# Transformer trunk: conditioned norms, rotary grouped attention, pooling mixer, feed-forward layers

A Trainium2 kernel in raw Bass, and a series of changes to it. Each change is traced through the code, then its result is given.

The kernel programs every engine by hand inside one `nc.Block()`, and semaphores alone order the engines. The printed slices fix the sizes: D = 1024 (FT = 8, NWO = 4), TT = 8, KT = 10, HD = 64, so `BLKS` has 26 blocks. SP loads weight units, Pool splits each into a high and a low part (`hi_step`, `w_split`), and PE multiplies the parts into eight PSUM banks, with ACT and the Vector engine emptying them. The conditioning rows are cut into `ada` units: from unit 8 up to `U_FA`, Pool or the Vector engine makes each weighted sum (`acc_pool`, `acc_dve`), and PE adds it over partitions into bank 7, raising `ada_sum` once per unit in ascending order. Attention, the output projection in 16 groups and the later layers follow, with each bank or buffer handed on by a counted wait.

## The inputs

The reference program's inputs, by name, type and shape:

~~~text
x: float32 [1, 1024, 1024]
c: float32 [1, 1024]
ctx: float32 [1, 256, 1024]
c_ctx: float32 [1024]
ada_w: float32 [2, 1024, 6144]
ada_b: float32 [2, 6144]
norm_w: float32 [2, 2, 1024]
attn_wqkv: float32 [1, 1024, 1536]
attn_q_gain: float32 [1, 64]
attn_k_gain: float32 [1, 64]
attn_wo: float32 [1, 1024, 1024]
pool_w: float32 [1, 4, 256, 256]
pool_b: float32 [1, 1024]
pool_scale: float32 [1, 1024]
sgu_w_in: float32 [0, 1024, 2048]
sgu_v_gain: float32 [0, 1024]
sgu_w_s: float32 [0, 8, 128, 128]
sgu_b_s: float32 [0, 8, 128]
sgu_w_out: float32 [0, 1024, 1024]
ffn_w_up: float32 [2, 1024, 5632]
ffn_conv_w: float32 [2, 3, 5632]
ffn_conv_b: float32 [2, 5632]
ffn_w_down: float32 [2, 2816, 1024]
final_norm: float32 [1024]
~~~

## The kernel

This version passes the check below. Parts that the changes do not touch are left out, as marked.

~~~python
import concourse.bass as bass
from concourse import mybir
from contextlib import ExitStack
def hybrid_trunk(nc, x, c, ctx, c_ctx, ada_w, ada_b, norm_w, wqkv, q_gain, k_gain, wo,
                 pool_w, pool_b, pool_scale, w_up, conv_w, conv_b, w_down, final_norm,
                 rope_cos, rope_sin, pool_edge, out):
    fp32 = mybir.dt.float32
    fp32r = mybir.dt.float32r
    ALU = mybir.AluOpType
    ACT = mybir.ActivationFunctionType
    AX = mybir.AxisListType
    P = 128
    NT, D = x.shape[1], x.shape[2]
    NC = ctx.shape[1]
    TT, CT, FT = NT // P, NC // P, D // P
    KT = TT + CT
    NK = KT * P
    HD = q_gain.shape[1]
    NH = wo.shape[1] // HD
    NKV = (wqkv.shape[2] // HD - NH) // 2
    GQ = NH // NKV
    HALF = 512
    FH = w_down.shape[1]
    HT = FH // P
    NI = HT // 2
    UC = 256
    MT = 6 * FT
    NU = 6 * D // UC
    EPS = 1e-6
    SCALE = float(HD) ** -0.5
    WINDOWS = (2, 4, 8, 16)
    PAD = WINDOWS[-1] // 2
    VW = 2 * HD + 2
    U_K, U_V, U_Q, U_WO = 0, 1, 2, 6
    NQU = NH * HD // UC
    NWO = D // UC
    U_F0 = U_WO + NWO
    U_POOL = U_F0 + 3 * NI
    U_F1 = U_POOL + 1
    KB = 1024
    base = (nc.sbuf_base + 63) // 64 * 64
    es = ExitStack()
    with es:
        def at(name, shape, off, dt=fp32):
            return nc.alloc_sbuf_tensor_at(name, shape, dt, offset=base + int(off))
        def sem(name):
            return es.enter_context(nc.semaphore(name))
# ... lines 48 to 81 left out
        PW = NT + 2 * PAD
# ... lines 83 to 89 left out
        SQ = [sq_a, sq_y, sq_b, sq_y]
        S_BANK = [4, 0, 4, 0]
# ... lines 92 to 105 left out
        def small(name, cols, dt=fp32):
            t = at(name, [P, cols], off[0], dt)
            off[0] += (4 * cols + 31) // 32 * 32
            return t
        NCONV = 4 * 2 * HT
        cst = small("cst", 2 * MT + 7 * FT + NCONV)
        C_NW, C_PB, C_PS, C_FN, C_CV = 2 * MT, 2 * MT + 4 * FT, 2 * MT + 5 * FT, 2 * MT + 6 * FT, 2 * MT + 7 * FT
        CV_W = [C_CV, C_CV + 2 * HT, C_CV + 4 * HT]
        CV_B = C_CV + 6 * HT
# ... lines 115 to 134 left out
        ps = es.enter_context(nc.psum_tensor("ps", [P, 8, HALF], fp32))
        def wide(b, n=2):
            return ps[:, b:b + n, :].rearrange("p a b -> p (a b)")
        rows_in = sem("rows_in"); c_in = sem("c_in"); gain_in = sem("gain_in"); rope_in = sem("rope_in")
# ... lines 139 to 150 left out
        xt_ready = sem("xt_ready"); t_ready = sem("t_ready"); h_split = sem("h_split")
        blk = sem("blk"); kq_out = sem("kq_out"); ssq_ready = sem("ssq_ready"); kq_std = sem("kq_std")
        roped = sem("roped"); v_hi_ready = sem("v_hi_ready"); v_out = sem("v_out"); tab_ready = sem("tab_ready")
        kT_ready = sem("kT_ready"); k_hi_ready = sem("k_hi_ready"); k_lo_ready = sem("k_lo_ready")
        qT_ready = sem("qT_ready"); q_hi_ready = sem("q_hi_ready"); q_lo_ready = sem("q_lo_ready")
        mx_ps = sem("mx_ps"); mx_red = sem("mx_red"); mneg_ready = sem("mneg_ready")
        mrow_ps = sem("mrow_ps"); mrow_ready = sem("mrow_ready")
        s_ps = sem("s_ps"); p_ready = sem("p_ready"); phi_ready = sem("phi_ready"); plo_ready = sem("plo_ready"); plo2_ready = sem("plo2_ready")
        pv_step = sem("pv_step"); o_copied = sem("o_copied"); o_turned = sem("o_turned"); o_ready = sem("o_ready")
        oT_ps = sem("oT_ps"); oT_hi = sem("oT_hi"); oT_lo = sem("oT_lo")
        xr_ps = sem("xr_ps"); xr_out = sem("xr_out"); wo_ps = sem("wo_ps"); wo_out = sem("wo_out")
        sq_ready = sem("sq_ready"); sq_added = sem("sq_added"); sq_used = sem("sq_used"); ss_std = sem("ss_std"); ss_rstd = sem("ss_rstd")
        bc_ready = sem("bc_ready"); nt_ready = sem("nt_ready"); n_hi = sem("n_hi"); n_lo = sem("n_lo"); n_lo_p = sem("n_lo_p")
# ... lines 164 to 169 left out
        NP_ = TT // 2
        BLKS = [(U_K, p) for p in range(NP_ + 1)] + [(U_V, p) for p in range(NP_ + 1)] \
            + [(U_Q + u, p) for u in range(NQU) for p in range(NP_)]
        KQ = [b for b, (u, _) in enumerate(BLKS) if u != U_V]
        VB = [b for b, (u, _) in enumerate(BLKS) if u == U_V]
        EARLY = 2 * D // UC
        NQA = D // UC * 2
        U_WA = EARLY + NQA
        U_FA = 2 * NU - 2 * (NI - 1)
        NWA = U_FA - U_WA
        NA1 = U_FA - NU
        ADA_AT = {2 + 3 * i: EARLY + i for i in range(NQA)}
        NG = NWO * 4
        POOL_ADA = range(EARLY, U_WA + 8, 2)
        DVE_ADA = [u for u in range(EARLY, U_FA) if u not in POOL_ADA]
        NE = EARLY // 2
        ada_e = ada_e + [ada_raw[1]]
        WO_ADA = {g: [u] for g, u in zip((0, 1, 3, 5, 7, 8, 9, 10, 11), [u for u in DVE_ADA if u >= U_WA])}
        def acc_of(u):
            sem_, units = (acc_pool, POOL_ADA) if u in POOL_ADA else (acc_dve, DVE_ADA)
            return sem_, NE + len([v for v in units if v <= u])
        def acc_at(u):
            if u < U_WA:
                return acc[u % 2], (u - 2 if u >= EARLY + 2 else None)
            k = u - U_WA
            return acc_w[k % 6], (u - 6 if k >= 6 else None)
        SLOT = [u % 2 for u in range(U_F0)] + ([0, 1] + [0, 2, 1] * (NI - 1) + [2]) + [1] + ([0, 1] + [0, 2, 1] * (NI - 1) + [2])
        NUNITS = len(SLOT)
        def nth(u):
            same = [v for v in range(u + 1) if SLOT[v] == SLOT[u]]
            return len(same), (same[-2] if len(same) > 1 else None)
        def cols_of(w, c0):
            return w[:, c0:c0 + UC].rearrange("(t p) n -> p t n", p=P)
# ... lines 203 to 221 left out
            if v == 3 * NI - 1:
                return dn_ps, 2 * FT * NI * (l + 1)
            i, kind = (0, 2 * v) if v < 2 else ((v + 1) // 3, (v + 1) % 3)
            assert kind != 1
            return up_ps, 4 * NI * l + 4 * i + kind + 2
        TURN_AT = {0: range(FT + 3, 2 * FT), 1: range(2 * FT, 2 * FT + 3), 2: range(2 * FT + 3, 3 * FT)}
        MODC_AT = 2 * FT
        SPLIT_AT = {EARLY: 2, EARLY + 2: 3, EARLY + 4: 4, EARLY + 6: 5}
        SPLIT_WO = {U_WA: U_WO + 2, U_WA + 4: U_WO + 3}
        NPA = NE + len(POOL_ADA)
        R2 = [0, 3 * (NI - 1) + 1]
        def raw3(s):
            return raw[s][:, :].rearrange("p (t n) -> p t n", n=UC)
        def hl(s):
            return (w_hi[s][:, :].rearrange("p (t n) -> p t n", n=UC),
                    w_lo[s][:, :].rearrange("p (t n) -> p t n", n=UC))
        def hl_down(s):
            return (w_hi[s][:, :].rearrange("p (t n) -> p t n", n=D),
                    w_lo[s][:, :].rearrange("p (t n) -> p t n", n=D))
        def heads(t):
            return t.rearrange("p a (h d) -> p a h d", d=HD)
        NS = KT
        HS = NS // 2
        NM = 3 * TT
        ROW = TURN_K = NS - 3
        TURN_Q = NS - 2
        LC = 640
        def pieces(s):
            h, e = divmod(s, NS)
            g, k = (h + 1, e + 1) if e < ROW else (h + 2, 0)
            return g, ([3 * k + i for i in range(3)] if g < NH and (e < ROW or e == NS - 1) else [])
        def new_k(s):
            h, e = divmod(s, NS)
            return (h + 2) // GQ if e == TURN_K and h + 2 < NH and (h + 2) % GQ == 0 else None
        HF = FT // 2
        MIX_IN = [f for i in range(HF) for f in (i, HF + i)]
        MIX_OUT = [f for i in range(0, HF, 2) for f in (i, i + 1, HF + i, HF + i + 1)]
        FB = [U_F0, U_F1]
        block = es.enter_context(nc.Block())
        def mix_tiles(e, win, hp, f0, step, done, lo_done, between=()):
            n = [0]
            def link(ins):
                n[0] += 1
                ins.then_inc(step, 1)
                e.wait_ge(step, n[0])
            def lo(i):
                e.wait_ge(n_hi, FT + 2 * i + (1 if f0 == 0 else 2))
                e.tensor_tensor(h_lo[:, f0 + i, :], hp[i % 2][:, PAD:PAD + NT],
                                h_hi[:, f0 + i, :].bitcast(fp32), ALU.subtract).then_inc(lo_done, 1)
            e.wait_ge(dn_out, 2 * FT * NI)
            for t in hp:
                e.memset(t[:, 0:PAD], 0.0).then_inc(pad_ready, 1)
                e.memset(t[:, PAD + NT:PW], 0.0).then_inc(pad_ready, 1)
            for i in range(HF):
# ... lines 276 to 279 left out
                W = WINDOWS[g]
# ... lines 281 to 316 left out
            def ada(u):
                l, v = divmod(u, NU)
                if u < EARLY:
                    sp.dma_start(ada_e[u][:, :, :], ada_w[l][:, v * UC:(v + 1) * UC].rearrange("(p t) n -> p t n", t=FT)
                                 ).then_inc(adae_in[u], 16)
                    return
                if u == EARLY + 1:
                    sp.wait_ge(acc_dve, NE)
                    sp.wait_ge(acc_pool, NE)
                if u >= EARLY + 2:
                    sp.wait_ge(*acc_of(u - 2))
                sp.dma_start(ada_raw[u % 2][:, :, :],
                             ada_w[l][:, v * UC:(v + 1) * UC].rearrange("(p t) n -> p t n", t=FT)
                             ).then_inc(ada_in[u % 2], 16)
            def load(u):
                n_, prev = nth(u)
                if prev is not None:
                    sp.wait_ge(w_split, prev + 1)
                sp.dma_start(raw3(SLOT[u]), unit_src(u)).then_inc(raw_in[SLOT[u]], 16)
# ... lines 336 to 356 left out
            def load_up(l, s, col, n_wait):
                if n_wait is not None:
                    sp.wait_ge(w_split, n_wait)
                sp.dma_start(raw3(s), w_up[l][:, bass.ds(col, UC)].rearrange("(t p) n -> p t n", p=P)
                             ).then_inc(raw_in[s], 16)
# ... lines 362 to 368 left out
            def load_ada(z, col):
                sp.dma_start(raw3(2), ada_w[1][:, bass.ds(col, UC)].rearrange("(p t) n -> p t n", t=FT)
                             ).then_inc(raw_in[2], 16)
# ... lines 372 to 402 left out
        def _(pool):
            chain = [0]
            PER_UNIT = FT + 2
            def split(dst_hi, dst_lo, src, done, k):
                pool.tensor_scalar(dst_hi, src, 1.0, 1.0, ALU.mult, ALU.mult).then_inc(hi_step, 1)
                pool.wait_ge(hi_step, k + 1)
                pool.tensor_tensor(dst_lo, src, dst_hi.bitcast(fp32), ALU.subtract).then_inc(done, 1)
            def split_unit(s, n_raw, last, k):
                pool.wait_ge(raw_in[s], n_raw)
                if last is not None:
                    pool.wait_ge(*last)
                pool.sem_inc(unit_here, 1)
                split(w_hi[s][:, :], w_lo[s][:, :], raw[s][:, :], w_split, k)
            pool.memset(ident[:, :], 0.0).then_inc(id_ready, 1)
            pool.wait_ge(id_ready, 1)
            pool.affine_select(out=ident[:, :], in_=ident[:, :], compare_op=ALU.not_equal, fill=1.0,
                               base=0, pattern=[[-1, P]], channel_multiplier=1).then_inc(id_ready, 1)
            def weigh(w, c0, dst, link, inc):
                for t in range(FT):
                    inc(pool.tensor_scalar(w[:, t, :], w[:, t, :], csil[:, c0 + t:c0 + t + 1], 1.0, ALU.mult, ALU.mult), t)
# ... lines 423 to 426 left out
                return pool.tensor_tensor(dst[:, :], w[:, 0, :], w[:, 1, :], ALU.add)
            def ada(u):
                if u == 1:
                    pool.wait_ge(csil_ready, 1)
                if u >= EARLY:
                    pool.wait_ge(ada_in[u % 2], 16 * ((u - EARLY) // 2 + 1))
                    if acc_at(u)[1] is not None:
                        pool.wait_ge(ada_sum, acc_at(u)[1] + 1)
                else:
                    pool.wait_ge(adae_in[u], 16)
                    pool.wait_ge(acc_dve, u // 2 + 1)
                def inc(ins, t):
                    chain[0] += 1
                    ins.then_inc(pstep, 1)
                    if t == FT - 1:
                        pool.wait_ge(pstep, chain[0])
                weigh(ada_e[u] if u < EARLY else ada_raw[u % 2], FT if u < EARLY else 0,
                      acc_c[u // 2] if u < EARLY else acc_at(u)[0], lambda ins: inc(ins, FT - 1), inc).then_inc(acc_pool, 1)
            def split_next(u):
                n_, prev = nth(u)
                if u == 1:
                    pool.wait_ge(mod_ready, 2)
                split_unit(SLOT[u], 16 * n_, None if prev is None else used(prev), u)
            ada(1)
# ... lines 451 to 454 left out
            for u in range(EARLY, U_WA, 2):
                ada(u)
                if u in SPLIT_AT:
                    split_next(SPLIT_AT[u])
            for u in range(2 + len(SPLIT_AT), U_WO + 2):
                split_next(u)
            for s in range(NH * NS):
                pool.wait_ge(p_ready, s + 1)
                if s >= 3:
                    pool.wait_ge(pv_step, s - 2)
                pool.tensor_scalar(p_hi[s % 3][:, :], p32[s % 2][:, :], 1.0, 1.0, ALU.mult, ALU.mult
                                   ).then_inc(phi_ready, 1)
                pool.wait_ge(phi_ready, s + 1)
                pool.tensor_tensor(p_lo[s % 3][:, LC:], p32[s % 2][:, LC:], p_hi[s % 3][:, LC:].bitcast(fp32),
                                   ALU.subtract).then_inc(plo2_ready, 1)
            for u in [v for v in POOL_ADA if v >= U_WA]:
                ada(u)
                if u in SPLIT_WO:
                    split_next(SPLIT_WO[u])
            split_next(U_F0); split_next(U_F0 + 1)
            def ada_ffn(i, z):
                pool.wait_ge(raw_in[2], i * 48 + (16 * z - 16))
                if z == 0:
                    pool.wait_ge(adaf_out, i)
                pool.sem_inc(unit_here, 1)
                base_ = chain[0]
                m = [0]
                def inc(ins, t):
                    m[0] += 1
                    ins.then_inc(pstep, 1)
                    if t == FT - 1:
                        pool.wait_ge(pstep, i * (2 * PER_UNIT) + ((z - 2) * PER_UNIT + m[0] + base_))
                weigh(raw3(2), 0, acc_f[z], lambda ins: inc(ins, FT - 1), inc).then_inc(acc_pool, 1)
                assert m[0] == PER_UNIT
            def norm_lo(k):
                S_ = mod[k // 2]
                for f in range(1, FT, 2):
                    pool.wait_ge(n_hi, k * FT + f + 1)
                    pool.tensor_scalar(t_buf[f % 4][:, :], t_buf[f % 4][:, :], S_[:, 3 * FT + f:3 * FT + f + 1], 1.0,
                                       ALU.add, ALU.mult).then_inc(nl_step, 1)
                    pool.wait_ge(nl_step, k // 2 * HF + f // 2 + 1)
                    pool.tensor_tensor(h_lo[:, f, :], t_buf[f % 4][:, :], h_hi[:, f, :].bitcast(fp32), ALU.subtract
# ... lines 497 to 516 left out
        def _(act):
# ... lines 518 to 540 left out
            def tok(t):
                return x_tok[:, t, :] if t < TT else c_tok[:, t - TT, :]
            act.wait_ge(cst_init, 2)
            for t in range(KT):
# ... lines 545 to 548 left out
                act.activation(junk[:, :], tok(t), ACT.Square, accum_out=ss[:, t:t + 1]).then_inc(x_sq, 1)
            act.wait_ge(x_sq, KT)
            act.activation(std[:, :], ss[:, :], ACT.Sqrt, bias=eps[:, :], scale=1.0 / D).then_inc(x_sq, 1)
            act.wait_ge(x_rstd, 1)
            for t in range(KT):
                act.activation(tok(t), tok(t), ACT.Copy, scale=rstd[:, t:t + 1]).then_inc(x_scaled, 1)
            for n_ in range(3 * FT):
                f, part = n_ % FT, n_ // FT
                w = HALF if part < 2 else NC
                if n_ % (2 * FT) == 0:
                    act.wait_ge(mod_ready, part // 2 + 1)
                act.wait_ge(xt_ready, n_ + 1)
                if n_ >= 2:
                    act.wait_ge(h_split, n_ - 1)
                A_, S_ = (nA[0], mod[0]) if part < 2 else (nA[1], modc)
                act.activation(t0[n_ % 2][:, 0:w], ps[:, 4 + n_ % 3, 0:w], ACT.Identity,
                               bias=S_[:, f:f + 1], scale=A_[:, f:f + 1]).then_inc(t_ready, 1)
            kq, vb = 0, 0
            for b, (u, p) in enumerate(BLKS):
                act.wait_ge(blk, b + 1)
                src = ps[:, b % 4, :].rearrange("p (a n) -> p a n", a=2)
                if u == U_V:
                    if vb == 0:
                        act.wait_ge(roped, kq)
                    act.activation(v_hl[:, 2 * p:2 * p + 2, :, 0:HD], heads(src), ACT.Copy).then_inc(v_hi_ready, 1)
                    vb += 1
                    continue
                dst = k_tok[:, 2 * p:2 * p + 2, :] if u == U_K else q_tok[:, 2 * p:2 * p + 2, (u - U_Q) * UC:(u - U_Q + 1) * UC]
                act.activation(dst, src, ACT.Copy).then_inc(astep, 1)
                if kq >= 1:
                    act.wait_ge(roped, kq)
                else:
                    act.wait_ge(h_split, 3 * FT)
                act.activation(s1[:, :], ps[:, b % 4, :], ACT.Square).then_inc(kq_out, 1)
                act.wait_ge(ssq_ready, kq + 1)
                act.activation(std[:, 0:8], ss[:, 0:8], ACT.Sqrt, bias=eps[:, :], scale=1.0 / HD).then_inc(kq_std, 1)
                kq += 1
            def k_copy(j):
                act.wait_ge(kT_ready, j + 1)
                if j >= 2:
                    act.wait_ge(s_ps, (j - 1) * GQ * KT)
                act.activation(ka[j % 2][0:HD, :], wide(5, 3)[0:HD, 0:NK], ACT.Copy).then_inc(k_hi_ready, 1)
                act.wait_ge(k_hi_ready, 2 * j + 1)
                act.activation(kb[j % 2][0:HD, :], ka[j % 2][0:HD, :].bitcast(fp32), ACT.Copy).then_inc(k_hi_ready, 1)
            def q_copy(h):
                act.wait_ge(qT_ready, h + 1)
                if h >= 2:
                    act.wait_ge(s_ps, (h - 1) * KT)
                act.activation(qa[h % 2][0:HD, :], wide(6)[0:HD, :], ACT.Copy).then_inc(q_hi_ready, 1)
                act.wait_ge(q_hi_ready, 2 * h + 1)
                act.activation(qa[h % 2][HD:2 * HD, :], qa[h % 2][0:HD, :].bitcast(fp32), ACT.Copy).then_inc(q_hi_ready, 1)
            def mrow(h):
                act.wait_ge(mrow_ps, h + 1)
                act.activation(qb[h % 2][HD:HD + 1, :], wide(6)[0:1, :], ACT.Copy).then_inc(mrow_ready, 1)
            def exps(s):
                act.wait_ge(s_ps, 2 * s + 2)
                if s >= 2:
                    act.wait_ge(plo_ready, s - 1)
                    act.wait_ge(plo2_ready, s - 1)
                b = 2 * (s % 2)
                act.activation(p32[s % 2][:, :], wide(b), ACT.Exp, scale=SCALE).then_inc(p_ready, 1)
            def o_copy(n_):
                act.wait_ge(pv_step, (n_ + 1) * (KT // 2))
                if n_ >= 2:
                    act.wait_ge(o_turned, n_ - 1)
                act.activation(o_t[n_ % 2][0:HD + 1, :], ps[0:HD + 1, 4, :], ACT.Copy).then_inc(o_copied, 1)
            act.wait_ge(roped, len(KQ))
            k_copy(0); q_copy(0); mrow(0)
            exps(0); exps(1)
            q_copy(1)
            for s in range(NH * NS):
                h, e = divmod(s, NS)
                if s % HS == 0 and s > 0:
                    o_copy(s // HS - 1)
# ... lines 623 to 631 left out
            for n_ in range(2 * FT):
                f, hf = n_ // 2, n_ % 2
                act.wait_ge(oT_ps, n_ + 1)
                act.activation(h_hi[:, f, hf * HALF:(hf + 1) * HALF], ps[:, n_ % 4, :], ACT.Copy).then_inc(oT_hi, 1)
            for n_ in range(2 * FT):
                f, hf = n_ % FT, n_ // FT
                act.wait_ge(xr_ps, n_ + 1)
                act.activation(xT[:, f, hf * HALF:(hf + 1) * HALF], ps[:, 4 + n_ % 2, :], ACT.Copy).then_inc(xr_out, 1)
            def square(k, m):
                R = len(SQ[k]) - 1
# ... lines 642 to 645 left out
            def norm_std(k):
                act.wait_ge(sq_used, k + 1)
                act.activation(std[:, 0:TT], ps[:, S_BANK[k], 0:TT], ACT.Sqrt, bias=eps[:, :], scale=1.0 / D).then_inc(ss_std, 1)
            def norm_hi(k, S_, c0):
                for f in range(FT):
                    act.wait_ge(nt_ready, k * FT + f + 1)
                    act.activation(h_hi[:, f, :], t_buf[f % 4][:, :], ACT.Identity,
                                   bias=S_[:, c0 + f:c0 + f + 1]).then_inc(n_hi, 1)
# ... lines 654 to 743 left out
        def _(dve):
            chain = [0]
            def link(ins):
                chain[0] += 1
                ins.then_inc(vstep, 1)
                dve.wait_ge(vstep, chain[0])
# ... lines 750 to 753 left out
            def ada(u):
                if u < EARLY:
                    dve.wait_ge(adae_in[u], 16)
                else:
                    dve.wait_ge(ada_in[u % 2], 16 * ((u - EARLY) // 2 + 1))
                if u == 1:
                    dve.wait_ge(csil_ready, 1)
                if u >= EARLY and acc_at(u)[1] is not None:
                    dve.wait_ge(ada_sum, acc_at(u)[1] + 1)
                dst = acc_x[u // 2] if u < EARLY else acc_at(u)[0]
                src = ada_e[u] if u < EARLY else ada_raw[u % 2]
                for t in range(FT):
                    w, s_ = src[:, t, :], csil[:, t:t + 1]
                    if t == 0:
                        ins = dve.tensor_scalar(dst[:, :], w, s_, None, ALU.mult)
                    else:
                        ins = dve.scalar_tensor_tensor(out=dst[:, :], in0=w, scalar=s_, in1=dst[:, :],
                                                       op0=ALU.mult, op1=ALU.add)
                    if t < FT - 1:
                        link(ins)
                ins.then_inc(acc_dve, 1)
            def norm_gain(dst, w0, scale):
                return dve.scalar_tensor_tensor(out=dst[:, :], in0=scale, scalar=1.0,
                                                in1=cst[:, C_NW + w0 * FT:C_NW + (w0 + 1) * FT],
                                                op0=ALU.add, op1=ALU.mult)
            def rotary_tables():
                dve.wait_ge(gain_in, 32)
                dve.wait_ge(rope_in, 32)
                for n_ in range(2):
                    g = gains[:, n_:n_ + 1, :]
                    dve.tensor_tensor(tabs[2 * n_][:, :, :], cosT[:, :, :], g.to_broadcast((P, TT, HD)), ALU.mult)
                    for r in range(2):
                        for s_ in range(2):
                            o0, i0 = 32 * r + 16 * s_, 32 * r + 16 * (1 - s_)
                            ins = dve.tensor_tensor(tabs[2 * n_ + 1][:, :, o0:o0 + 16], sinT[:, :, o0:o0 + 16],
                                                    gains[:, n_:n_ + 1, i0:i0 + 16].to_broadcast((P, TT, 16)), ALU.mult)
                ins.then_inc(tab_ready, 1)
            for u in range(1, EARLY, 2):
                ada(u)
                if u == 5:
                    dve.wait_ge(x_sq, KT + 1)
                    dve.reciprocal(rstd[:, :], std[:, :]).then_inc(x_rstd, 1)
                    rotary_tables()
            dve.wait_ge(ada_sum, EARLY)
            dve.wait_ge(cst_ready, 1)
            link(dve.tensor_tensor(mod[0][:, 0:2 * FT], ps[:, 7, 0:2 * FT], cst[:, 0:2 * FT], ALU.add))
            norm_gain(nA[0], 0, mod[0][:, FT:2 * FT]).then_inc(mod_ready, 1)
            for n_ in range(3 * FT):
                f, part = n_ % FT, n_ // FT
# ... lines 803 to 805 left out
                if n_ == MODC_AT:
                    dve.wait_ge(adac_sum, 1)
                    link(dve.tensor_tensor(modc[:, :], ps[:, 7, MT:MT + 2 * FT], cst[:, 0:2 * FT], ALU.add))
                    norm_gain(nA[1], 0, modc[:, FT:2 * FT]).then_inc(mod_ready, 1)
                dve.wait_ge(t_ready, n_ + 1)
                if n_ == 0:
                    dve.wait_ge(acc_pool, NE - 1)
                if n_ == 2 * FT:
                    dve.wait_ge(xt_ready, 2 * FT)
                link(dve.tensor_copy(hi, t0[n_ % 2][:, 0:w]))
                dve.tensor_tensor(lo, t0[n_ % 2][:, 0:w], hi.bitcast(fp32), ALU.subtract).then_inc(h_split, 1)
            dve.wait_ge(tab_ready, 1)
            kq, vb = 0, 0
            for b, (u, p) in enumerate(BLKS):
                if u == U_V:
                    if vb == 0:
                        dve.wait_ge(roped, kq)
                        dve.memset(v_hl[:, :, :, HD:HD + 2].bitcast(fp32), 1.0)
                    dve.wait_ge(v_hi_ready, vb + 1)
                    dve.tensor_tensor(v_hl[:, 2 * p:2 * p + 2, :, HD + 2:VW],
                                      heads(ps[:, b % 4, :].rearrange("p (a n) -> p a n", a=2)),
                                      v_hl[:, 2 * p:2 * p + 2, :, 0:HD].bitcast(fp32), ALU.subtract).then_inc(v_out, 1)
                    vb += 1
                else:
                    dst = k_tok[:, 2 * p:2 * p + 2, :] if u == U_K else q_tok[:, 2 * p:2 * p + 2, (u - U_Q) * UC:(u - U_Q + 1) * UC]
                    s1h = s1[:, :].rearrange("p (a d) -> p a d", d=HD)
                    dve.wait_ge(kq_out, kq + 1)
                    dve.tensor_reduce(ss[:, 0:8], s1h, AX.X, ALU.add).then_inc(ssq_ready, 1)
                    dve.wait_ge(kq_std, kq + 1)
                    link(dve.reciprocal(rstd[:, 0:8], std[:, 0:8]))
# ... lines 836 to 838 left out
                    if u == U_K and p == NP_:
                        dve.tensor_tensor(dst.rearrange("p a (h d) -> p (a h) d", d=HD),
                                          dst.rearrange("p a (h d) -> p (a h) d", d=HD),
                                          gains[:, 1:2, :].to_broadcast((P, 8, HD)), ALU.mult).then_inc(roped, 1)
                    else:
                        cos, sin = (tabs[2], tabs[3]) if u == U_K else (tabs[0], tabs[1])
# ... lines 845 to 854 left out
                        link(ins)
                        dve.tensor_tensor(dst, s1[:, :].rearrange("p (a n) -> p a n", a=2),
                                          s2[:, :].rearrange("p (a n) -> p a n", a=2), ALU.add).then_inc(roped, 1)
                    kq += 1
                if ADA_AT.get(b) in DVE_ADA:
                    ada(ADA_AT[b])
            dve.wait_ge(ada_sum, U_WA)
            dve.tensor_tensor(mod[0][:, 2 * FT:2 * U_WA], ps[:, 7, 2 * FT:2 * U_WA], cst[:, 2 * FT:2 * U_WA], ALU.add
                              ).then_inc(mod_ready, 1)
            dve.wait_ge(id_ready, 2)
            dve.tensor_copy(id_r[:, :], ident[:, :])
            for i in range(2):
                ins = dve.memset(kb[i][HD:HD + 1, :].bitcast(fp32), 1.0)
            ins.then_inc(id_ready, 1)
            def k_lo(j):
                dve.wait_ge(k_hi_ready, 2 * j + 1)
                dve.tensor_tensor(ka[j % 2][HD:2 * HD, :], wide(5, 3)[0:HD, 0:NK],
                                  ka[j % 2][0:HD, :].bitcast(fp32), ALU.subtract).then_inc(k_lo_ready, 1)
            def q_lo(h):
                dve.wait_ge(q_hi_ready, 2 * h + 1)
                dve.tensor_tensor(qb[h % 2][0:HD, :], wide(6)[0:HD, :],
                                  qa[h % 2][0:HD, :].bitcast(fp32), ALU.subtract).then_inc(q_lo_ready, 1)
            def maxes(h, n_):
                t, piece = divmod(n_, 3)
                w = min(HALF, NK - piece * HALF)
                g = h * 3 * TT + n_
                dve.wait_ge(mx_ps, g + 1)
                dve.tensor_reduce(mx[h % 2][:, n_:n_ + 1], ps[:, 6 + g % 2, 0:w], AX.X, ALU.max).then_inc(mx_red, 1)
            def neg_max(h):
                dve.wait_ge(mx_red, (h + 1) * 3 * TT)
                link(dve.tensor_reduce(mxr[:, :], mx[h % 2][:, :].rearrange("p (t k) -> p t k", k=3), AX.X, ALU.max))
                dve.tensor_scalar(mneg[h % 2][:, :], mxr[:, :], -1.0, None, ALU.mult).then_inc(mneg_ready, 1)
            def p_low(s):
                dve.wait_ge(phi_ready, s + 1)
                dve.tensor_tensor(p_lo[s % 3][:, 0:LC], p32[s % 2][:, 0:LC], p_hi[s % 3][:, 0:LC].bitcast(fp32),
                                  ALU.subtract).then_inc(plo_ready, 1)
            def o_norm(n_):
                h, hf = divmod(n_, 2)
                dve.wait_ge(o_turned, n_ + 1)
                src = ps[:, 5, 0:4 * (HD + 2)].rearrange("p (t d) -> p t d", d=HD + 2)
                link(dve.reciprocal(rden[:, :].rearrange("p (t o) -> p t o", o=1), src[:, :, HD:HD + 1]))
                dve.tensor_tensor(q_tok[:, 4 * hf:4 * hf + 4, h * HD:(h + 1) * HD], src[:, :, 0:HD],
                                  rden[:, :].rearrange("p (t o) -> p t o", o=1).to_broadcast((P, 4, HD)),
                                  ALU.mult).then_inc(o_ready, 1)
            k_lo(0); q_lo(0)
            for n_ in range(NM):
                maxes(0, n_)
            neg_max(0)
            p_low(0)
            q_lo(1)
            for n_ in range(3):
                maxes(1, n_)
            for s in range(NH * NS):
# ... lines 908 to 924 left out
            for n_ in range(2 * FT):
                f, hf = n_ // 2, n_ % 2
                dve.wait_ge(oT_hi, n_ + 1)
                dve.tensor_tensor(h_lo[:, f, hf * HALF:(hf + 1) * HALF], ps[:, n_ % 4, :],
                                  h_hi[:, f, hf * HALF:(hf + 1) * HALF].bitcast(fp32), ALU.subtract).then_inc(oT_lo, 1)
            def add_square(k, m):
                R = len(SQ[k]) - 1
                dve.wait_ge(sq_ready, k * FT + m + 1)
                if m > 1:
                    dve.wait_ge(sq_added, k * (FT - 1) + m - 1)
                dve.tensor_tensor(SQ[k][0][:, :], SQ[k][0][:, :], SQ[k][(m - 1) % R + 1][:, :], ALU.add).then_inc(sq_added, 1)
            for g in range(NG):
                f, hf = g // 2, g % 2
# ... lines 938 to 952 left out
            def norm_rstd(k):
                dve.wait_ge(ss_std, k + 1)
                dve.reciprocal(rstd[:, 0:TT], std[:, 0:TT]).then_inc(ss_rstd, 1)
            def norm_t(k, m, A_):
                f = MIX_IN[m] if k == 1 else m
                R = 2 if k == 1 else 4
# ... lines 959 to 1014 left out
                def ada_out(i):
                    dve.wait_ge(adaf_sum, i)
                    dve.tensor_tensor(mod[1][:, bass.ds(i * 4 + (2 * NA1 - 4), 4)], ps[:, 4, 0:4],
                                      cst[:, bass.ds(i * 4 + (MT + 2 * NA1 - 4), 4)], ALU.add).then_inc(adaf_out, 1)
# ... lines 1019 to 1044 left out
            def t_(m):
                return lambda: norm_t(1, m, nA[3])
            def conv_constants():
                dve.wait_ge(rows_t, 2)
                dve.tensor_copy(cst[:, C_CV:C_CV + NCONV], ps[:, 5, 0:NCONV]).then_inc(cst_ready, 1)
# ... lines 1050 to 1072 left out
        def _(pe):
            def product(dst, terms, first=True, last=True):
                n_ = len(terms)
                for k, (ah, al, bh, bl) in enumerate(terms):
                    pe.matmul(dst, ah, bh, start=(k == 0 and first), stop=False)
                    pe.matmul(dst, ah, bl, start=False, stop=False)
                    mm = pe.matmul(dst, al, bh, start=False, stop=(k == n_ - 1 and last))
                return mm
# ... lines 1081 to 1086 left out
            def ada(u):
                if u == 0:
                    pe.wait_ge(cst_init, 2)
                    pe.wait_ge(csil_ready, 1)
                if u == EARLY:
                    pe.wait_ge(mod_ready, 2)
                v = u % NU
                if u < EARLY and u % 2 == 0:
                    pe.wait_ge(adae_in[u], 16)
                    for j in range(UC // P):
                        q = 2 * v + j
                        for t in range(FT):
                            mm = pe.matmul(ps[:, 7, q:q + MT + 1:MT], ada_e[u][:, t, j * P:(j + 1) * P],
                                           csil[:, t:t + FT + 1:FT], start=t == 0, stop=t == FT - 1)
                    mm.then_inc(ada_sum, 1)
                    return
                if u < EARLY:
                    pe.wait_ge(acc_dve, u // 2 + 1)
                else:
                    pe.wait_ge(*acc_of(u))
                src = acc_x[u // 2] if u < EARLY else acc_at(u)[0]
                for j in range(UC // P):
                    mm = pe.matmul(ps[:, 7, 2 * v + j:2 * v + j + 1], src[:, j * P:(j + 1) * P],
                                   one[:, :], start=True, stop=True)
                mm.then_inc(ada_sum, 1)
# ... lines 1112 to 1134 left out
            for b, (u, p) in enumerate(BLKS):
                if u < U_WO and (b == 0 or BLKS[b - 1][0] != u):
                    pe.wait_ge(w_split, u + 1)
                if u == U_K:
                    pe.wait_ge(h_split, FT * (p // (NP_ // 2) + 1))
                if b >= 4:
                    c_ = b - 4
                    if BLKS[c_][0] == U_V:
                        pe.wait_ge(v_out, VB.index(c_) + 1)
                    else:
                        pe.wait_ge(kq_out, KQ.index(c_) + 1)
                bh, bl = hl(SLOT[u])
                for a in range(2):
# ... lines 1148 to 1152 left out
                    mm = product(ps[:, b % 4, a * UC:(a + 1) * UC], terms)
                mm.then_inc(blk, 1)
                for n_ in TURN_AT.get(b, ()):
                    turn_x(n_)
                if b - 2 in ADA_AT:
                    ada(ADA_AT[b - 2])
            def turn_k(j):
                for t in range(KT):
                    mm = pe.transpose(wide(5, 3)[0:HD, t * P:(t + 1) * P], k_tok[:, t, j * HD:(j + 1) * HD], ident[:, :])
                mm.then_inc(kT_ready, 1)
            def turn_q(h):
                for t in range(TT):
                    mm = pe.transpose(wide(6)[0:HD, t * P:(t + 1) * P], q_tok[:, t, h * HD:(h + 1) * HD], ident[:, :])
                mm.then_inc(qT_ready, 1)
            def max_scores(h, n_):
                t, piece = divmod(n_, 3)
                w = min(HALF, NK - piece * HALF)
                g = h * NM + n_
                if n_ == 0:
                    pe.wait_ge(q_hi_ready, 2 * h + 2)
                    pe.wait_ge(q_lo_ready, h + 1)
                    pe.wait_ge(k_lo_ready, h // GQ + 1)
                if g >= 2:
                    pe.wait_ge(mx_red, g - 1)
                pe.matmul(ps[:, 6 + g % 2, 0:w], qa[h % 2][:, t * P:(t + 1) * P],
                          ka[h // GQ % 2][:, piece * HALF:piece * HALF + w], start=True, stop=True).then_inc(mx_ps, 1)
            def max_row(h):
                pe.wait_ge(mneg_ready, h + 1)
                for t in range(TT):
                    mm = pe.matmul(wide(6)[0:1, t * P:(t + 1) * P], mneg[h % 2][:, t:t + 1], id_r[:, :], start=True, stop=True)
                mm.then_inc(mrow_ps, 1)
            def scores(s, a):
                h, e = divmod(s, NS)
                hf, kp = divmod(e, HS)
                if a == 0:
                    if e == 0:
                        pe.wait_ge(mrow_ready, h + 1)
                        if h % GQ == 0:
                            pe.wait_ge(k_hi_ready, 2 * (h // GQ) + 2)
                    if s >= 2:
                        pe.wait_ge(p_ready, s - 1)
                A_, B_ = ka[h // GQ % 2], kb[h // GQ % 2]
                qs = slice(hf * HALF, (hf + 1) * HALF)
                ks = slice((2 * kp + a) * P, (2 * kp + a + 1) * P)
                dst = ps[:, 2 * (s % 2) + a, :]
                pe.matmul(dst, A_[:, ks], qa[h % 2][:, qs], start=True, stop=False)
                pe.matmul(dst, B_[0:HD + 1, ks], qb[h % 2][0:HD + 1, qs], start=False, stop=True).then_inc(s_ps, 1)
            def values(s, a):
                h, e = divmod(s, NS)
# ... lines 1202 to 1218 left out
            def turn_o(n_):
                pe.wait_ge(o_copied, n_ + 1)
                if n_ >= 1:
                    pe.wait_ge(o_ready, n_)
                for t in range(4):
                    mm = pe.transpose(ps[:, 5, t * (HD + 2):t * (HD + 2) + HD + 1], o_t[n_ % 2][0:HD + 1, t * P:(t + 1) * P],
                                      ident[0:HD + 1, 0:HD + 1])
                mm.then_inc(o_turned, 1)
            pe.wait_ge(roped, len(KQ))
            pe.wait_ge(id_ready, 3)
            pe.wait_ge(mod_ready, 3)
            turn_k(0)
            pe.wait_ge(k_lo_ready, 1)
            turn_q(0)
            for n_ in range(NM):
                max_scores(0, n_)
            max_row(0)
            for s in range(2):
                scores(s, 0); scores(s, 1)
            pe.wait_ge(mrow_ready, 1)
            turn_q(1)
            for n_ in range(3):
                max_scores(1, n_)
            for s in range(NH * NS):
# ... lines 1243 to 1263 left out
                if e == TURN_Q and h + 2 < NH:
                    pe.wait_ge(mrow_ready, h + 2)
                    if (h + 2) % GQ == 0:
                        pe.wait_ge(k_lo_ready, (h + 2) // GQ + 1)
                    turn_q(h + 2)
            turn_o(2 * NH - 1)
            def norm_sum(k):
                pe.wait_ge(sq_added, (k + 1) * (FT - 1))
                for t in range(TT):
                    mm = pe.matmul(ps[:, S_BANK[k], t:t + 1], SQ[k][0][:, t * P:(t + 1) * P], one[:, :],
                                   start=True, stop=True)
                mm.then_inc(sq_used, 1)
# ... lines 1276 to 1297 left out
            for g in range(NG):
# ... lines 1299 to 1301 left out
                if g % 4 == 0:
                    pe.wait_ge(w_split, u + 1)
                if g < 4:
                    pe.wait_ge(oT_lo, 2 * FT)
                else:
                    pe.wait_ge(wo_out, g - 3)
                ah, al = hl(SLOT[u])
                cs, hs_ = slice(o * P, (o + 1) * P), slice(hf * HALF, (hf + 1) * HALF)
                product(ps[:, g % 4, :], [(ah[:, k, cs], al[:, k, cs], h_hi[:, k, hs_], h_lo[:, k, hs_]) for k in range(FT)]
                        ).then_inc(wo_ps, 1)
                if U_WA <= U_WA + g - 3 < U_FA:
                    ada(U_WA + g - 3)
            norm_sum(0)
            def norm_spread(k):
                pe.wait_ge(ss_rstd, k + 1)
                for t in range(TT):
                    mm = pe.matmul(wide(6)[:, t * P:(t + 1) * P], rstd[:, t:t + 1].to_broadcast((P, P)), ident[:, :],
                                   start=True, stop=True)
                mm.then_inc(bc_ready, 1)
            def ffn(l):
                b, ub, hb, db = FB[l], 4 * NI * l, 2 * NI * l, 16 * NI * l
                def up(gate, i, u):
                    s = gate
                    ah, al = hl(s)
                    pe.wait_ge(w_split, u + 1)
                    for j in range(2):
                        n_ = i * 4 + (ub + 2 * gate + j)
# ... lines 1329 to 1343 left out
                def down(i, u, last=False):
                    ah, al = hl_down(2)
                    if l == 0 and not (isinstance(i, int) and i == 0):
                        pe.wait_ge(adaf_out, i + 1)
                    pe.wait_ge(w_split, u + 1)
                    pe.wait_ge(g_lo_ready, i * 2 + (hb + 2))
                    for n_ in range(16):
# ... lines 1351 to 1411 left out
_INS = ["x", "c", "ctx", "c_ctx", "ada_w", "ada_b", "norm_w", "attn_wqkv", "attn_q_gain", "attn_k_gain", "attn_wo",
# ... lines 1413 to 1429 left out
def kernel(**inputs):
# ... lines 1431 to 1438 left out
    for name, a in given:
        a = _np.ascontiguousarray(a)
        arrays[f"in_{name}_dram"] = a
        args.append(nc.dram_tensor(f"in_{name}_dram", a.shape, _mybir.dt.from_np(a.dtype), kind="ExternalInput").ap())
    args.append(nc.dram_tensor("out_0_dram", inputs["x"].shape, _mybir.dt.float32, kind="ExternalOutput").ap())
# ... lines 1444 to 1447 left out
~~~

## The check

Each version is built for the chip and then run in the instruction-level simulator with its race detector on. The run must end, and the outputs must be finite and agree with the reference within bounds. A version can fail by a data race (a PSUM bank conflict among them), a semaphore race, a deadlock, NaN or inf, wrong values, a read of memory that it has not written, or a refusal by the build. The simulator fills memory that was never written with NaN and refuses most reads of bytes that still belong to an earlier tile.

## Change 1, to the kernel above

This one passes the check and is taken as given; a later change starts from it.

~~~diff
--- before.py
+++ after.py
@@ -154,6 +154,7 @@
         kT_ready = sem("kT_ready"); k_hi_ready = sem("k_hi_ready"); k_lo_ready = sem("k_lo_ready")
         qT_ready = sem("qT_ready"); q_hi_ready = sem("q_hi_ready"); q_lo_ready = sem("q_lo_ready")
         mx_ps = sem("mx_ps"); mx_red = sem("mx_red"); mneg_ready = sem("mneg_ready")
+        mx0_ps = sem("mx0_ps"); mx0_red = sem("mx0_red"); ones_ready = sem("ones_ready")
         mrow_ps = sem("mrow_ps"); mrow_ready = sem("mrow_ready")
         s_ps = sem("s_ps"); p_ready = sem("p_ready"); phi_ready = sem("phi_ready"); plo_ready = sem("plo_ready"); plo2_ready = sem("plo2_ready")
         pv_step = sem("pv_step"); o_copied = sem("o_copied"); o_turned = sem("o_turned"); o_ready = sem("o_ready")
~~~

## Change 2, on top of change 1

This one passes the check and is taken as given; later changes start from it.

~~~diff
--- before.py
+++ after.py
@@ -228,7 +228,7 @@
         TURN_AT = {0: range(FT + 3, 2 * FT), 1: range(2 * FT, 2 * FT + 3), 2: range(2 * FT + 3, 3 * FT)}
         MODC_AT = 2 * FT
         SPLIT_AT = {EARLY: 2, EARLY + 2: 3, EARLY + 4: 4, EARLY + 6: 5}
-        SPLIT_WO = {U_WA: U_WO + 2, U_WA + 4: U_WO + 3}
+        SPLIT_WO = {U_WA + 2: U_WO + 2}
         NPA = NE + len(POOL_ADA)
         R2 = [0, 3 * (NI - 1) + 1]
         def raw3(s):
@@ -459,6 +459,11 @@
                     split_next(SPLIT_AT[u])
             for u in range(2 + len(SPLIT_AT), U_WO + 2):
                 split_next(u)
+            pool.wait_ge(blk, len(BLKS))
+            pool.wait_ge(w_split, U_WO + 2)
+            for i in range(2):
+                pool.memset(kb[i][HD:HD + 1, :].bitcast(fp32), 1.0).then_inc(ones_ready, 1)
+                pool.wait_ge(ones_ready, i + 1)
             for s in range(NH * NS):
                 pool.wait_ge(p_ready, s + 1)
                 if s >= 3:
@@ -472,7 +477,7 @@
                 ada(u)
                 if u in SPLIT_WO:
                     split_next(SPLIT_WO[u])
-            split_next(U_F0); split_next(U_F0 + 1)
+            split_next(U_WO + 3); split_next(U_F0); split_next(U_F0 + 1)
             def ada_ffn(i, z):
                 pool.wait_ge(raw_in[2], i * 48 + (16 * z - 16))
                 if z == 0:
@@ -613,8 +618,11 @@
                 if n_ >= 2:
                     act.wait_ge(o_turned, n_ - 1)
                 act.activation(o_t[n_ % 2][0:HD + 1, :], ps[0:HD + 1, 4, :], ACT.Copy).then_inc(o_copied, 1)
+            act.wait_ge(blk, len(BLKS))
+            k_copy(0); q_copy(0)
+            act.activation(std[:, 8:9], eps[:, :], ACT.Exp)
+            mrow(0)
             act.wait_ge(roped, len(KQ))
-            k_copy(0); q_copy(0); mrow(0)
             exps(0); exps(1)
             q_copy(1)
             for s in range(NH * NS):
@@ -863,10 +871,7 @@
             dve.tensor_tensor(mod[0][:, 2 * FT:2 * U_WA], ps[:, 7, 2 * FT:2 * U_WA], cst[:, 2 * FT:2 * U_WA], ALU.add
                               ).then_inc(mod_ready, 1)
             dve.wait_ge(id_ready, 2)
-            dve.tensor_copy(id_r[:, :], ident[:, :])
-            for i in range(2):
-                ins = dve.memset(kb[i][HD:HD + 1, :].bitcast(fp32), 1.0)
-            ins.then_inc(id_ready, 1)
+            dve.tensor_copy(id_r[:, :], ident[:, :]).then_inc(id_ready, 1)
             def k_lo(j):
                 dve.wait_ge(k_hi_ready, 2 * j + 1)
                 dve.tensor_tensor(ka[j % 2][HD:2 * HD, :], wide(5, 3)[0:HD, 0:NK],
@@ -878,12 +883,15 @@
             def maxes(h, n_):
                 t, piece = divmod(n_, 3)
                 w = min(HALF, NK - piece * HALF)
-                g = h * 3 * TT + n_
+                g = (h - 1) * NM + n_
                 dve.wait_ge(mx_ps, g + 1)
                 dve.tensor_reduce(mx[h % 2][:, n_:n_ + 1], ps[:, 6 + g % 2, 0:w], AX.X, ALU.max).then_inc(mx_red, 1)
             def neg_max(h):
-                dve.wait_ge(mx_red, (h + 1) * 3 * TT)
-                link(dve.tensor_reduce(mxr[:, :], mx[h % 2][:, :].rearrange("p (t k) -> p t k", k=3), AX.X, ALU.max))
+                if h > 0:
+                    dve.wait_ge(mx_red, h * NM)
+                    link(dve.tensor_reduce(mxr[:, :], mx[h % 2][:, :].rearrange("p (t k) -> p t k", k=3), AX.X, ALU.max))
+                else:
+                    dve.wait_ge(mx0_red, TT)
                 dve.tensor_scalar(mneg[h % 2][:, :], mxr[:, :], -1.0, None, ALU.mult).then_inc(mneg_ready, 1)
             def p_low(s):
                 dve.wait_ge(phi_ready, s + 1)
@@ -898,8 +906,9 @@
                                   rden[:, :].rearrange("p (t o) -> p t o", o=1).to_broadcast((P, 4, HD)),
                                   ALU.mult).then_inc(o_ready, 1)
             k_lo(0); q_lo(0)
-            for n_ in range(NM):
-                maxes(0, n_)
+            for t in range(TT):
+                dve.wait_ge(mx0_ps, t + 1)
+                dve.tensor_reduce(mxr[:, t:t + 1], wide(3 * (t % 2), 3)[:, 0:NK], AX.X, ALU.max).then_inc(mx0_red, 1)
             neg_max(0)
             p_low(0)
             q_lo(1)
@@ -1168,7 +1177,7 @@
             def max_scores(h, n_):
                 t, piece = divmod(n_, 3)
                 w = min(HALF, NK - piece * HALF)
-                g = h * NM + n_
+                g = (h - 1) * NM + n_
                 if n_ == 0:
                     pe.wait_ge(q_hi_ready, 2 * h + 2)
                     pe.wait_ge(q_lo_ready, h + 1)
@@ -1225,15 +1234,27 @@
                     mm = pe.transpose(ps[:, 5, t * (HD + 2):t * (HD + 2) + HD + 1], o_t[n_ % 2][0:HD + 1, t * P:(t + 1) * P],
                                       ident[0:HD + 1, 0:HD + 1])
                 mm.then_inc(o_turned, 1)
-            pe.wait_ge(roped, len(KQ))
-            pe.wait_ge(id_ready, 3)
+            pe.wait_ge(roped, 2 * NP_ + 1)
             pe.wait_ge(mod_ready, 3)
             turn_k(0)
             pe.wait_ge(k_lo_ready, 1)
             turn_q(0)
-            for n_ in range(NM):
-                max_scores(0, n_)
+            pe.wait_ge(q_hi_ready, 2)
+            pe.wait_ge(q_lo_ready, 1)
+            pe.wait_ge(v_out, len(VB))
+            pe.wait_ge(kq_out, len(KQ))
+            for t in range(TT):
+                if t >= 2:
+                    pe.wait_ge(mx0_red, t - 1)
+                for piece in range(3):
+                    w = min(HALF, NK - piece * HALF)
+                    mm = pe.matmul(ps[:, 3 * (t % 2) + piece, 0:w], qa[0][:, t * P:(t + 1) * P],
+                                   ka[0][:, piece * HALF:piece * HALF + w], start=True, stop=True)
+                mm.then_inc(mx0_ps, 1)
+            pe.wait_ge(id_ready, 3)
             max_row(0)
+            pe.wait_ge(mx0_red, TT)
+            pe.wait_ge(ones_ready, 2)
             for s in range(2):
                 scores(s, 0); scores(s, 1)
             pe.wait_ge(mrow_ready, 1)
@@ -1310,8 +1331,8 @@
                 cs, hs_ = slice(o * P, (o + 1) * P), slice(hf * HALF, (hf + 1) * HALF)
                 product(ps[:, g % 4, :], [(ah[:, k, cs], al[:, k, cs], h_hi[:, k, hs_], h_lo[:, k, hs_]) for k in range(FT)]
                         ).then_inc(wo_ps, 1)
-                if U_WA <= U_WA + g - 3 < U_FA:
-                    ada(U_WA + g - 3)
+                if 0 <= g - 4 < NWA:
+                    ada(U_WA + g - 4)
             norm_sum(0)
             def norm_spread(k):
                 pe.wait_ge(ss_rstd, k + 1)
~~~

## Change 3, on top of change 2

~~~diff
--- before.py
+++ after.py
@@ -181,11 +181,11 @@
         NA1 = U_FA - NU
         ADA_AT = {2 + 3 * i: EARLY + i for i in range(NQA)}
         NG = NWO * 4
-        POOL_ADA = range(EARLY, U_WA + 8, 2)
+        POOL_ADA = range(EARLY, U_WA + 4, 2)
         DVE_ADA = [u for u in range(EARLY, U_FA) if u not in POOL_ADA]
         NE = EARLY // 2
         ada_e = ada_e + [ada_raw[1]]
-        WO_ADA = {g: [u] for g, u in zip((0, 1, 3, 5, 7, 8, 9, 10, 11), [u for u in DVE_ADA if u >= U_WA])}
+        WO_ADA = {g: [u] for g, u in zip((0, 2, 3, 4, 5, 6, 7, 8, 9, 10), [u for u in DVE_ADA if u >= U_WA])}
         def acc_of(u):
             sem_, units = (acc_pool, POOL_ADA) if u in POOL_ADA else (acc_dve, DVE_ADA)
             return sem_, NE + len([v for v in units if v <= u])
@@ -477,7 +477,7 @@
                 ada(u)
                 if u in SPLIT_WO:
                     split_next(SPLIT_WO[u])
-            split_next(U_WO + 3); split_next(U_F0); split_next(U_F0 + 1)
+            split_next(U_F0); split_next(U_F0 + 1)
             def ada_ffn(i, z):
                 pool.wait_ge(raw_in[2], i * 48 + (16 * z - 16))
                 if z == 0:
~~~

The change moves two `ada` units from Pool to the Vector engine, respaces `WO_ADA`, and drops `split_next(U_WO + 3)` from the line after Pool's loop. Two things are to be checked: whether every unit up to `U_F0` is still split in order, so that `hi_step` and `w_split` reach the values waited for, and whether each unit in `WO_ADA` can obtain its `acc_w` buffer without a circular wait on `ada_sum`.

`split_next(u)` passes `u` as `k`; `split` raises `hi_step` once and then waits `pool.wait_ge(hi_step, k + 1)`. Units 0 to 5 are split early, `range(2 + len(SPLIT_AT), U_WO + 2)` gives 6 and 7, and `SPLIT_WO = {U_WA + 2: U_WO + 2}` gives 8. With NWO = 4, `U_WO + 3` is 9 and `U_F0` is 10, and no call for 9 remains.

When Pool enters unit 10, `hi_step` is 9. Its own `tensor_scalar` makes it 10, and the wait asks for 11. The next increment belongs to `split_next(U_F0 + 1)`, behind this wait on Pool's own queue, so Pool waits for itself. Its subtraction never issues, `w_split` stays at 9, and PE's group 12, the first on unit 9, asks for 10.

`WO_ADA` puts 17 at group 0, 19 at 2 and each later unit u at group u − 17. From unit 22 on, u reuses the `acc_w` buffer of u − 6, summed by PE in group u − 18. No circle forms there; the missing unit alone stops Pool, then PE.

Verdict: it deadlocks.

Result: the version deadlocked.

~~~text
DeadlockException: Deadlock detected!
simulate(): machine quiescent with 6 timeline(s) still parked — deadlock:
  Core 0: PL waits for an instruction of its own.
  The program has branches, so an instruction said to be still to come may never run.
  Core 0: PL is stuck at I-1417 (TensorTensor, kernel.py:410): hi_step (Sem129) is 10 and must be >= 11. PL I-1421 (TensorScalarPtr, kernel.py:408) would add 1, but comes 2 instructions after this wait, on the same engine; 11 more instructions would add to it.
  Core 0: SP is stuck at I-260 (DMACopy, kernel.py:361): w_split (Sem131) is 9 and must be >= 10. PL I-1417 (TensorTensor, kernel.py:410) would add 1, but PL is stuck at it; 12 more instructions would add to it.
[cut]
~~~

## Change 4, on top of change 2

~~~diff
--- before.py
+++ after.py
@@ -179,13 +179,13 @@
         U_FA = 2 * NU - 2 * (NI - 1)
         NWA = U_FA - U_WA
         NA1 = U_FA - NU
-        ADA_AT = {2 + 3 * i: EARLY + i for i in range(NQA)}
+        ADA_AT = {3 + 2 * i + i // 4: EARLY + i for i in range(NQA)}
         NG = NWO * 4
-        POOL_ADA = range(EARLY, U_WA + 8, 2)
+        POOL_ADA = range(EARLY, U_WA + 4, 2)
         DVE_ADA = [u for u in range(EARLY, U_FA) if u not in POOL_ADA]
         NE = EARLY // 2
         ada_e = ada_e + [ada_raw[1]]
-        WO_ADA = {g: [u] for g, u in zip((0, 1, 3, 5, 7, 8, 9, 10, 11), [u for u in DVE_ADA if u >= U_WA])}
+        WO_ADA = {g: [u] for g, u in zip((0, 2, 3, 4, 5, 6, 7, 8, 9, 10), [u for u in DVE_ADA if u >= U_WA])}
         def acc_of(u):
             sem_, units = (acc_pool, POOL_ADA) if u in POOL_ADA else (acc_dve, DVE_ADA)
             return sem_, NE + len([v for v in units if v <= u])
@@ -226,6 +226,7 @@
             assert kind != 1
             return up_ps, 4 * NI * l + 4 * i + kind + 2
         TURN_AT = {0: range(FT + 3, 2 * FT), 1: range(2 * FT, 2 * FT + 3), 2: range(2 * FT + 3, 3 * FT)}
+        MOD_AT = max(ADA_AT) + 4
         MODC_AT = 2 * FT
         SPLIT_AT = {EARLY: 2, EARLY + 2: 3, EARLY + 4: 4, EARLY + 6: 5}
         SPLIT_WO = {U_WA + 2: U_WO + 2}
@@ -569,9 +570,18 @@
                 A_, S_ = (nA[0], mod[0]) if part < 2 else (nA[1], modc)
                 act.activation(t0[n_ % 2][:, 0:w], ps[:, 4 + n_ % 3, 0:w], ACT.Identity,
                                bias=S_[:, f:f + 1], scale=A_[:, f:f + 1]).then_inc(t_ready, 1)
+            def k_copy(j):
+                act.wait_ge(kT_ready, j + 1)
+                if j >= 2:
+                    act.wait_ge(s_ps, (j - 1) * GQ * KT)
+                act.activation(ka[j % 2][0:HD, :], wide(5, 3)[0:HD, 0:NK], ACT.Copy).then_inc(k_hi_ready, 1)
+                act.wait_ge(k_hi_ready, 2 * j + 1)
+                act.activation(kb[j % 2][0:HD, :], ka[j % 2][0:HD, :].bitcast(fp32), ACT.Copy).then_inc(k_hi_ready, 1)
             kq, vb = 0, 0
             for b, (u, p) in enumerate(BLKS):
                 act.wait_ge(blk, b + 1)
+                if b == len(BLKS) - 1:
+                    k_copy(0)
                 src = ps[:, b % 4, :].rearrange("p (a n) -> p a n", a=2)
                 if u == U_V:
                     if vb == 0:
@@ -589,13 +599,6 @@
                 act.wait_ge(ssq_ready, kq + 1)
                 act.activation(std[:, 0:8], ss[:, 0:8], ACT.Sqrt, bias=eps[:, :], scale=1.0 / HD).then_inc(kq_std, 1)
                 kq += 1
-            def k_copy(j):
-                act.wait_ge(kT_ready, j + 1)
-                if j >= 2:
-                    act.wait_ge(s_ps, (j - 1) * GQ * KT)
-                act.activation(ka[j % 2][0:HD, :], wide(5, 3)[0:HD, 0:NK], ACT.Copy).then_inc(k_hi_ready, 1)
-                act.wait_ge(k_hi_ready, 2 * j + 1)
-                act.activation(kb[j % 2][0:HD, :], ka[j % 2][0:HD, :].bitcast(fp32), ACT.Copy).then_inc(k_hi_ready, 1)
             def q_copy(h):
                 act.wait_ge(qT_ready, h + 1)
                 if h >= 2:
@@ -618,8 +621,7 @@
                 if n_ >= 2:
                     act.wait_ge(o_turned, n_ - 1)
                 act.activation(o_t[n_ % 2][0:HD + 1, :], ps[0:HD + 1, 4, :], ACT.Copy).then_inc(o_copied, 1)
-            act.wait_ge(blk, len(BLKS))
-            k_copy(0); q_copy(0)
+            q_copy(0)
             act.activation(std[:, 8:9], eps[:, :], ACT.Exp)
             mrow(0)
             act.wait_ge(roped, len(KQ))
@@ -823,9 +825,19 @@
                     dve.wait_ge(xt_ready, 2 * FT)
                 link(dve.tensor_copy(hi, t0[n_ % 2][:, 0:w]))
                 dve.tensor_tensor(lo, t0[n_ % 2][:, 0:w], hi.bitcast(fp32), ALU.subtract).then_inc(h_split, 1)
+            def k_lo(j):
+                dve.wait_ge(k_hi_ready, 2 * j + 1)
+                dve.tensor_tensor(ka[j % 2][HD:2 * HD, :], wide(5, 3)[0:HD, 0:NK],
+                                  ka[j % 2][0:HD, :].bitcast(fp32), ALU.subtract).then_inc(k_lo_ready, 1)
             dve.wait_ge(tab_ready, 1)
             kq, vb = 0, 0
             for b, (u, p) in enumerate(BLKS):
+                if b == MOD_AT:
+                    dve.wait_ge(ada_sum, U_WA)
+                    dve.tensor_tensor(mod[0][:, 2 * FT:2 * U_WA], ps[:, 7, 2 * FT:2 * U_WA], cst[:, 2 * FT:2 * U_WA], ALU.add
+                                      ).then_inc(mod_ready, 1)
+                if b == len(BLKS) - 1:
+                    k_lo(0)
                 if u == U_V:
                     if vb == 0:
                         dve.wait_ge(roped, kq)
@@ -867,15 +879,8 @@
                     kq += 1
                 if ADA_AT.get(b) in DVE_ADA:
                     ada(ADA_AT[b])
-            dve.wait_ge(ada_sum, U_WA)
-            dve.tensor_tensor(mod[0][:, 2 * FT:2 * U_WA], ps[:, 7, 2 * FT:2 * U_WA], cst[:, 2 * FT:2 * U_WA], ALU.add
-                              ).then_inc(mod_ready, 1)
             dve.wait_ge(id_ready, 2)
             dve.tensor_copy(id_r[:, :], ident[:, :]).then_inc(id_ready, 1)
-            def k_lo(j):
-                dve.wait_ge(k_hi_ready, 2 * j + 1)
-                dve.tensor_tensor(ka[j % 2][HD:2 * HD, :], wide(5, 3)[0:HD, 0:NK],
-                                  ka[j % 2][0:HD, :].bitcast(fp32), ALU.subtract).then_inc(k_lo_ready, 1)
             def q_lo(h):
                 dve.wait_ge(q_hi_ready, 2 * h + 1)
                 dve.tensor_tensor(qb[h % 2][0:HD, :], wide(6)[0:HD, :],
@@ -905,7 +910,7 @@
                 dve.tensor_tensor(q_tok[:, 4 * hf:4 * hf + 4, h * HD:(h + 1) * HD], src[:, :, 0:HD],
                                   rden[:, :].rearrange("p (t o) -> p t o", o=1).to_broadcast((P, 4, HD)),
                                   ALU.mult).then_inc(o_ready, 1)
-            k_lo(0); q_lo(0)
+            q_lo(0)
             for t in range(TT):
                 dve.wait_ge(mx0_ps, t + 1)
                 dve.tensor_reduce(mxr[:, t:t + 1], wide(3 * (t % 2), 3)[:, 0:NK], AX.X, ALU.max).then_inc(mx0_red, 1)
~~~

The change respaces `ADA_AT` and `WO_ADA`, moves two `ada` units to the Vector engine, and brings the `mod[0]` update and `k_copy(0)`/`k_lo(0)` inside the block loops. Two things are to be checked: whether `turn_k(0)`, `k_copy(0)` and `k_lo(0)` depend on nothing issued after them in the last block, and whether `ada_sum` can reach `U_WA` by `MOD_AT` with bank 7 intact until that read.

`BLKS` runs K in blocks 0–4, V in 5–9, Q in 10–25. After block 25 PE's `turn_k(0)` waits for `roped` 9, raised by block 13, and `mod_ready` 3, raised by the Vector engine at `MOD_AT`. ACT reaches `k_copy(0)` with block 24's work issued; the Vector engine's `k_lo(0)` needs only that copy's first `k_hi_ready`. Then ACT's block 25 waits for `roped` 20, from block 24, and raises `kq_out` 21. The chain `turn_k`, `k_copy`, `k_lo`, block 25 runs one way.

`ADA_AT` has keys 3, 5, 7, 9, 12, 14, 16, 18 for units 8 to 15, so `MOD_AT` is 22. PE sums each unit two blocks later: unit 15, made by the Vector engine in block 18, after block 20. That block needs `kq_out` only from block 16, so `ada_sum` reaches 16 without block 22.

The blocks write banks `b % 4`. Bank 7's next writer is `turn_k(0)` through `wide(5, 3)`, behind `mod_ready` 3, which the `mod[0]` read itself raises. Bank 7 is intact when read. The `WO_ADA` units wait backwards as well: unit u from 22, in Vector group u − 17, needs `ada(u - 6)`, which PE issues after group u − 18.

Verdict: it passes the check.

Result: the version passed the check.

## Change 5, on top of change 2

~~~diff
--- before.py
+++ after.py
@@ -181,11 +181,11 @@
         NA1 = U_FA - NU
         ADA_AT = {2 + 3 * i: EARLY + i for i in range(NQA)}
         NG = NWO * 4
-        POOL_ADA = range(EARLY, U_WA + 8, 2)
+        POOL_ADA = range(EARLY, U_WA + 4, 2)
         DVE_ADA = [u for u in range(EARLY, U_FA) if u not in POOL_ADA]
         NE = EARLY // 2
         ada_e = ada_e + [ada_raw[1]]
-        WO_ADA = {g: [u] for g, u in zip((0, 1, 3, 5, 7, 8, 9, 10, 11), [u for u in DVE_ADA if u >= U_WA])}
+        WO_ADA = {g: [u] for g, u in zip((0, 2, 3, 4, 5, 6, 7, 8, 9, 10), [u for u in DVE_ADA if u >= U_WA])}
         def acc_of(u):
             sem_, units = (acc_pool, POOL_ADA) if u in POOL_ADA else (acc_dve, DVE_ADA)
             return sem_, NE + len([v for v in units if v <= u])
~~~

The change shortens `POOL_ADA` by two units, which passes them to the Vector engine, and gives `WO_ADA` ten new group positions. Two things are to be checked: whether each Vector `ada` at its new group waits only for `ada_sum` and `ada_in` counts that PE and SP can reach without it, and whether the `WO_ADA` positions cover every unit of `DVE_ADA` from `U_WA` on, keeping `acc_dve` and `acc_pool` counts exact.

`EARLY` is 8 and `U_WA` 16, so `POOL_ADA` ends at 18. `WO_ADA` puts 17 at group 0, 19 at 2 and each unit u from 20 at group u − 17. Six `acc_w` buffers serve units 16 to 21 without a wait; unit u from 22 waits for PE's `ada(u - 6)`, issued after group u − 18, one group earlier. PE's group G waits for Vector group G − 4 through `wo_out`, and its `ada` takes unit G + 12, made by Pool (16, 18) or in Vector group G − 5. SP's load of u waits for `acc_of(u - 2)`, an earlier unit. Each of these leads to an earlier group or to Pool's 16 or 18, which wait for no group, so none closes.

PE's `0 <= g - 4 < NWA` spans groups 4 to 15, so `NWA` is at most 12: two Pool units and at most ten Vector units, 17, 19 and 20 to 27, for ten positions. They run in ascending order, as `acc_of` counts: 17 gives `acc_dve` 9, 27 gives 18; Pool's 16 and 18 give `acc_pool` 9 and 10. Key `U_WA + 2` of `SPLIT_WO` is 18, still a Pool unit, so unit 8 is split.

Verdict: it passes the check.

Result: the version passed the check.
